# A change to a kernel

A Trainium2 kernel in raw Bass. Each change is traced through the code before it is run; then its result is given, and at the end why.

## The inputs

From the reference program:

~~~python
D_MODEL = 1024
BATCH = 1
SEQ = 256
DEPTH = 2
DEC_BATCH = 8
DEC_SEQ = 4
PAST_LEN = 1024
PAGE_SIZE = 128
HEAD_DIM = 64
N_HEADS = D_MODEL // HEAD_DIM
H_SB = N_HEADS // 2
H_MOBA = N_HEADS - H_SB
MOBA_BLOCK = 256
MOBA_TOPK = 3
NSA_HQ = N_HEADS
NSA_HKV = 4
NSA_GROUP = NSA_HQ // NSA_HKV
CMP_BLOCK = 32
CMP_STRIDE = 16
CMP_HIDDEN = 256
SLC_BLOCK = 64
SLC_TOPK = 16
WINDOW = 512
D_FF = ((8 * D_MODEL + 3 * 256 - 1) // (3 * 256)) * 256
ROPE_THETA = 10000.0
NORM_EPS = 1e-6
SB_QBLOCK = 128
GATHER_QBLOCK = 16
N_EVEN = (DEPTH + 1) // 2
N_ODD = DEPTH // 2
EVEN_IN = 3 * N_HEADS * HEAD_DIM
ODD_IN = NSA_HQ * HEAD_DIM + 6 * NSA_HKV * HEAD_DIM + 3 * NSA_HQ
NEG_BIG = -1e30
FORCE_SCORE = 1e9
kernel_name = 'hybrid_stickbreak_moba_nsa_step'
_drawn_inputs = setup_inputs
def setup_inputs(seed: int = 0) -> dict:
    key = jax.random.key(seed)
    ks = jax.random.split(key, 24)
    n_pages = PAST_LEN // PAGE_SIZE
    n_pool = (5 * DEC_BATCH * n_pages + 3) // 4
    win_eff = min(WINDOW, PAST_LEN)
    f32 = jnp.float32
    def nrm(k, shape, scale=1.0):
        return jax.random.normal(k, shape, f32) * scale
    def gain(k, shape):
        return 1.0 + 0.02 * jax.random.normal(k, shape, f32)
    page_table = jax.random.permutation(ks[0], n_pool)[:DEC_BATCH * n_pages].reshape(DEC_BATCH, n_pages).astype(jnp.int32)
    return {
        'x_prompt': nrm(ks[1], (BATCH, SEQ, D_MODEL)),
        'x_sample': nrm(ks[2], (DEC_BATCH, DEC_SEQ, D_MODEL)),
        'cache_kv0': nrm(ks[3], (N_EVEN, n_pool, PAGE_SIZE, 2, N_HEADS, HEAD_DIM)),
        'cache_kv1': nrm(ks[4], (N_ODD, n_pool, PAGE_SIZE, 4, NSA_HKV, HEAD_DIM)),
        'state_win': nrm(ks[5], (N_ODD, DEC_BATCH, win_eff, 2, NSA_HKV, HEAD_DIM)),
        'page_table': page_table,
        'g_mix0': gain(ks[6], (N_EVEN, D_MODEL)),
        'w_in0': nrm(ks[7], (N_EVEN, D_MODEL, EVEN_IN), D_MODEL ** -0.5),
        'g_q0': gain(ks[8], (N_EVEN, HEAD_DIM)),
        'g_k0': gain(ks[9], (N_EVEN, HEAD_DIM)),
        'w_out0': nrm(ks[10], (N_EVEN, N_HEADS * HEAD_DIM, D_MODEL), (N_HEADS * HEAD_DIM) ** -0.5),
        'g_mix1': gain(ks[11], (N_ODD, D_MODEL)),
        'w_in1': nrm(ks[12], (N_ODD, D_MODEL, ODD_IN), D_MODEL ** -0.5),
        'g_q1': gain(ks[13], (N_ODD, HEAD_DIM)),
        'g_k1': gain(ks[14], (N_ODD, 3, HEAD_DIM)),
        'cmp_pe': nrm(ks[15], (N_ODD, 2, CMP_BLOCK, HEAD_DIM), 0.1),
        'cmp_w1': nrm(ks[16], (N_ODD, 2, CMP_BLOCK * HEAD_DIM, CMP_HIDDEN), (CMP_BLOCK * HEAD_DIM) ** -0.5),
        'cmp_w2': nrm(ks[17], (N_ODD, 2, CMP_HIDDEN, HEAD_DIM), CMP_HIDDEN ** -0.5),
        'w_out1': nrm(ks[18], (N_ODD, NSA_HQ * HEAD_DIM, D_MODEL), (NSA_HQ * HEAD_DIM) ** -0.5),
        'g_ffn': gain(ks[19], (DEPTH, D_MODEL)),
        'w_gu': nrm(ks[20], (DEPTH, D_MODEL, 2 * D_FF), D_MODEL ** -0.5),
        'w_down': nrm(ks[21], (DEPTH, D_FF, D_MODEL), D_FF ** -0.5),
    }
def setup_inputs(seed=0):
    import zlib
    import numpy as np
    out = dict(_drawn_inputs(seed))
    spreads = {}
    factors = {'g_mix0': 2.722,
     'g_q0': 8.0,
     'g_k0': 5.224,
     'g_mix1': 2.819,
     'g_q1': 8.0,
     'g_k1': 4.141,
     'g_ffn': 2.985,
     'cmp_pe': 4.449}
    for name, (base, spread) in spreads.items():
        noise = np.random.default_rng([zlib.crc32(name.encode()), seed]).standard_normal(out[name].shape)
        drawn = base * np.exp(spread * noise) if base else spread * noise
        out[name] = __import__('jax').numpy.asarray(drawn.astype(out[name].dtype))
    for name, factor in factors.items():
        out[name] = (out[name] * factor).astype(out[name].dtype)
    return out
~~~

## The kernel

This version passes the check below. Parts that the changes do not touch are left out, as marked.

~~~python
from contextlib import ExitStack
import concourse.bass as bass
from concourse import mybir
import numpy as np
F32 = mybir.dt.float32
I32 = mybir.dt.int32
ALU = mybir.AluOpType
ACT = mybir.ActivationFunctionType
AX = mybir.AxisListType.X
P = 128
D = 1024
KD = D // P
TP, NB, NQ = 256, 8, 4
TS = NB * NQ
T = TP + TS
PAST, PAGE = 1024, 128
NPG = PAST // PAGE
HD, NH, NKV = 64, 16, 4
# ... lines 19 to 33 left out
SLOTS = 3
# ... lines 35 to 39 left out
PRODUCTS = (0, 3, 1, 2)
GATE_ORDER = (1, 2, 0)
GU_STEPS = FT // 2
GU_ORDER = (1, 2, 3, 5, 6, 7, 4)
# ... lines 44 to 49 stand in the diff
    c["ident"] = np.eye(P)
    c["mean"] = np.full((P, P), 1.0 / D)
    r = np.arange(P)
    same = (r[:, None] // 16 == r[None, :] // 16) & (r[:, None] % 4 == r[None, :] % 4)
# ... lines 54 to 71 left out
    for name, per in (("0", 32), ("1", 64)):
        ok, past = [], []
        for g in range(NB * per // P):
            b = g * (P // per) + q // per
            ok.append((tok // NQ == b) & (tok % NQ <= q % NQ))
            past.append((tok // NQ == b) & (tok % NQ < q % NQ))
# ... lines 78 to 90 left out
def trunk(nc, off, x_prompt, x_sample, cache_kv0, cache_kv1, state_win, page_table, w_in0, w_out0, w_in1, w_out1,
# ... lines 92 to 94 left out
    with ctx:
        def sb(name, cols, dt=F32, rows=P):
            return ctx.enter_context(nc.sbuf_tensor(name, [rows, cols], dt))
        def sem(name):
            return ctx.enter_context(nc.semaphore(name))
        hT = sb("hT", KD * T)[:].rearrange("p (k t) -> p k t", t=T)
        xT = sb("xT", KD * T)[:].rearrange("p (k t) -> p k t", t=T)
        oT = xT
# ... lines 103 to 106 left out
        proj_t = sb("proj", 3 * N0)
        proj = proj_t[:].rearrange("p (t n) -> p t n", t=3)
# ... lines 109 to 117 left out
        qT = sb("qT", KD * T)[:].rearrange("p (k t) -> p k t", t=T)
        kT = sb("kT", KD * T)[:].rearrange("p (k t) -> p k t", t=T)
# ... lines 120 to 122 left out
        actT = big[:, 0:FT * T].rearrange("p (f t) -> p f t", t=T)
# ... lines 124 to 130 left out
        R = sb("rows", 4 * RW)[:].rearrange("p (r n) -> p r n", r=4)
        pq = sb("pq", 2944)
        qb0 = pq[:, 0:2048].rearrange("p (b i c) -> p b i c", b=NB, i=8)
        PT0 = qT.rearrange("p k t -> p (k t)").rearrange("p (y c n) -> p y c n", y=2, c=9)
        qb1 = pq[:, 0:1024].rearrange("p (b i c) -> p b i c", b=NB, i=2)
        PT1 = pq[:, 1024:2944].rearrange("p (j n) -> p j n", j=15)
        KR = [x.rearrange("p (h o n) -> p h o n", h=NKV, o=8)
              for x in (kT.rearrange("p k t -> p (k t)")[:, 0:2048], pq[:, 0:2048])]
# ... lines 139 to 144 stand in the diff
                proj_t[:, 3 * N0 - HK * HT:3 * N0]]
        tsum = [x.rearrange("p (k n) -> p k n", k=HK) for x in tsum]
        hidp = pq[:, 2304:2304 + 4 * 64].rearrange("p (j n) -> p j n", j=4)
        hid_rows = pq[:, 1024:1024 + 2 * CH].rearrange("p (k n) -> p k n", k=2)
        kc = sb("kc", NB * 2 * NCS)[:].rearrange("p (b i n) -> p b i n", b=NB, i=2)
        vc = sb("vc", NB * KVW)[:].rearrange("p (b n) -> p b n", b=NB)
# ... lines 151 to 159 left out
        rst = R[:, 3, 0:T]
        smp_t = sb("smp", 2 * P)
        smp = smp_t[:].rearrange("p (b n) -> p b n", b=2)
        pages = sb("pages", NB * NPG, I32, 1)
# ... lines 164 to 169 left out
        ps = [ctx.enter_context(nc.psum_tensor(f"ps{i}", [P, 512], F32)) for i in range(8)]
# ... lines 171 to 175 left out
        def rep(ap, axis, n):
            a = ap.unsqueeze(axis)
            shape = list(a.shape)
            shape[axis] = n
            return a.broadcast_to(shape)
        s_gain, s_io, s_const, s_kv, s_out, s_w1 = (sem(n) for n in ("s_gain", "s_io", "s_const", "s_kv", "s_out", "s_w1"))
        s_slot = [sem(f"s_slot{i}") for i in range(SLOTS)]
        s_half = [sem(f"s_half{i}") for i in range(SLOTS)]
        s_slot.append(sem("s_slot3"))
        s_half.append(sem("s_half3"))
# ... lines 186 to 198 left out
        a_te, a_pv, a_oe = [sem(f"pkept{i}") for i in L2], [sem(f"pvdone{i}") for i in L2], [sem(f"pokept{i}") for i in L2]
# ... lines 200 to 206 left out
        v_t, v_e = [sem(f"o_turned{i}") for i in L2], [sem(f"o_kept{i}") for i in L2]
        i_m, i_e, i_w, i_p = sem("cmp_max"), sem("cmp_exp"), sem("cmp_probs"), sem("importance")
        i_r = sem("importance_read")
        c_b, c_x, c_h, c_he, c_w, c_we = (sem(n) for n in ("cmp_weights_summed", "cmp_data_summed", "cmp_hidden", "cmp_silu", "cmp_out", "cmp_kept"))
        c_a, c_y, s_w2 = sem("cmp_doubled"), sem("cmp_combined"), sem("cmp_last_weights")
        c_g = sem("cmp_second_data_summed")
        p_h, p_he, p_w, p_we = (sem(n) for n in ("pcmp_hidden", "pcmp_silu", "pcmp_out", "pcmp_kept"))
# ... lines 214 to 219 stand in the diff
        NUX, NUW, NDW, NDX = 6, 4 * (GU_STEPS - 1), 16, 7
        d_p, d_e = [sem(f"down_done{i}") for i in L2], [sem(f"down_added{i}") for i in L2]
        d_w, d_x = sem("down_weights_summed"), sem("act_summed")
        ch = sem("vector_chain")
# ... lines 224 to 242 left out
        plan = []
        for i, n in enumerate(IN_ORDER[0]):
            plan.append((("in", 0, n), in_p[0], 3 * (i + 1)))
        plan.insert(1, (("late",), None, 0))
        for cc in range(16):
            plan.append((("k0", cc), k_p[0], 8 * (cc + 1)))
            if cc == 2:
                plan.append((("w1r", 0), None, 0))
# ... lines 251 to 253 left out
        def value_steps(n):
            bp, quarter = n // 4, n % 4
            steps.append(("v", bp, quarter))
            if quarter == 3:
                steps.append(("pick", bp))
                if bp >= 1:
                    steps.append(("back", bp - 1))
# ... lines 261 to 263 left out
        steps.append(("sums", 0))
        value_steps(2)
        for i in range(64):
            kp, a = i // 8, i % 8
            ta = a - (kp == 0)
            if kp < 7 and 0 <= ta < 4:
                steps.append(("turned", kp + 1, 2 * ta))
            if a == 3 and kp >= 1:
                steps.append(("second", kp - 1))
            steps.append(("product", i, 0))
            if kp < 7 and 0 <= ta < 4:
                steps.append(("turned", kp + 1, 2 * ta + 1))
            steps.append(("product", i, 1))
            if 20 <= i < 26:
                steps.append(("weights", i - 20))
            if i in V_AFTER:
                value_steps(V_AFTER[i])
            if i == 60:
                steps.append(("back", 3))
        at = {s: n for n, s in enumerate(steps)}
# ... lines 284 to 286 left out
        for step in steps:
# ... lines 288 to 290 left out
                entry, when = (("cmp", step[1]), k_p[1], 8 * (step[1] + 1)), at[("turned", step[1], 7)]
            else:
                continue
            plan.append(entry)
# ... lines 295 to 301 stand in the diff
                last = (1, 2)[n % 2], (1, 4)[n % 2]
                done = max(DOWN_ORDER[n // 2].index(x) for x in last) + 1
                plan.append((("down", l, n), d_p[l], 7 * (n // 2) + done))
        ffn_plan(0)
        for i, n in enumerate(IN_ORDER[1]):
            plan.append((("in", 1, n), in_p[1], 3 * (i + 1)))
        plan.append((("w1", 0), p_h, 1))
        plan.append((("w1", 1), p_h, 3))
# ... lines 310 to 315 left out
        for kind, b in order:
            plan.append(((kind, b),) + ((k_p[2], 6 * (b + 1)) if kind == "k1" else (v_c[1], 2 * (b // 2) + 2)))
        ffn_plan(1)
        place, landed, fill = {}, {}, [0] * SLOTS
        landed_half, fill_half = {}, [0] * SLOTS
        ringed = [e for e in plan if e[2]]
# ... lines 322 to 326 left out
        fill, fill_half = fill + [0], fill_half + [0]
        for i, e in enumerate(wide[:first_slim] + slim + wide[first_slim:]):
# ... lines 329 to 332 left out
            fill[s] += 16 * n_dmas(e[0])
            place[e[0]], landed[e[0]] = s, fill[s]
# ... lines 335 to 349 left out
        def take(eng, *name):
            s = place[name]
            eng.wait_ge(s_slot[s], landed[name])
            if name in landed_half:
                eng.wait_ge(s_half[s], landed_half[name])
            return narrow[:, s, :] if name[0] in ("k1", "v1") else ring[:, s, :]
        def gu_weights(eng, l, n):
            s = take(eng, "gu", l, n).rearrange("p (h k y j c) -> p h k y j c", h=2, k=4, y=2, j=2)
            q = {(j, kh): s[:, kh, :, :, j, :] for j in range(2) for kh in range(2)}
            b = gsum[n % 2]
# ... lines 360 to 365 stand in the diff
            return {1: q[0, 0], 2: q[0, 1], 4: q[1, 1], 0: q[1, 0],
                    5: dsum[0], 6: dsum[1], 7: dsum[2], 3: dsum[3]}
        def down_out(cg):
            b = ((0, 1, 2), (3, 4, 5))[cg % 2]
            return {x: ps[b[n // 3]][:, (n % 3) * HT:(n % 3 + 1) * HT] for n, x in enumerate(DOWN_ORDER[cg])}
        def page(eng, b, pg):
            return bass.ds(eng.value_load(pages[0:1, b * NPG + pg:b * NPG + pg + 1], min_val=0,
# ... lines 373 to 381 left out
        def chunk_pair(x, s):
            return ((x[0], x[2], ALU.subtract), (x[1], x[2], ALU.add), (x[2], x[1], ALU.subtract), (x[1], x[3], ALU.subtract))[s]
        def cmp_out(u, si, n):
            return ps[2 * (u % 2) + si // 2][:, (si % 2) * 169:(si % 2) * 169 + n]
        def kept_k1(eng, b, i):
            if b % 2 == 0 and i % 2 == 1:
                eng.wait_ge(k_d[2], 3 * (b // 2) + i // 2 + 1)
            else:
                eng.wait_ge(k_a[2], 9 * (b // 2) + (3 + i + 1 if b % 2 else i // 2 + 1))
        block = ctx.enter_context(nc.Block())
        @block.sync
        def _(sp):
# ... lines 394 to 405 left out
            for name, _, _ in plan:
# ... lines 407 to 410 left out
                if kind == "w1r":
                    sp.wait_ge(t_p[0], 12)
                    sp.wait_ge(s_kv, 48)
# ... lines 414 to 480 left out
        def _(pe):
            mm = nc.tensor.matmul
            def turn(out, in_, rows=P):
                return nc.tensor.transpose(out, in_, C("ident", 0, rows, rows))
            def fill(bank, n, w=512):
                for _ in range(n):
                    mm(bank[:, 0:w], C("ident"), ct[:, 0:w], start=True, stop=True)
# ... lines 488 to 501 left out
            def mean_cols(i):
                pe.wait_ge(n_ac, i + 1)
                mm(ps[7][:, 0:T], C("mean"), sqT[:, 0, :], start=True, stop=True).then_inc(n_ps, 1)
# ... lines 505 to 549 left out
            def prompt0():
                def scores(j):
# ... lines 552 to 560 left out
                    for e in range(2):
                        mm(s[e][:, P:3 * P], q[e][:, P:2 * P], k[e][:, 0:2 * P], start=True, stop=True).then_inc(a_s[0], 1)
# ... lines 563 to 569 left out
                def values(j):
                    pe.wait_ge(a_te[0], 2 * j + 2)
                    if j >= 2:
                        pe.wait_ge(a_oe[0], j - 1)
# ... lines 574 to 582 left out
                for j in range(NH // 2 + 1):
# ... lines 584 to 587 left out
                    if j < NH // 2:
                        if j >= 2:
                            pe.wait_ge(a_oe[0], j - 1)
# ... lines 591 to 594 left out
            def decode_k0():
                pe.wait_ge(qb_d[0], 1)
                for cc in range(17):
                    if cc < 16:
                        src = take(pe, "k0", cc)
                    for pp in range(4):
                        for p in range(2 * pp, 2 * pp + 2) if cc < 16 else ():
# ... lines 602 to 604 left out
                            elif i == 0:
                                pe.wait_ge(a_oe[0], 8)
# ... lines 607 to 609 left out
                        if cc >= 1:
# ... lines 611 to 618 left out
                            for p in range(2 * pp, 2 * pp + 2):
                                for bl in range(4):
                                    last = mm(ps[(p // 4) * 2 + pg // 4][32 * bl:32 * bl + 32, (pg % 4) * P:(pg % 4 + 1) * P],
# ... lines 622 to 626 left out
                    if cc == 8 or cc == 16:
# ... lines 628 to 630 left out
                        for p in range(8):
                            for bl in range(4):
                                last = mm(ps[4][32 * bl:32 * bl + 32, (p // 4) * 32:(p // 4) * 32 + 32], qb0[:, 4 * g + bl, p, :],
                                          kT[:, p, TP:T], start=p % 4 == 0, stop=p % 4 == 3)
                        last.then_inc(k_n[0], 1)
            def turn_o(l, i):
                pe.wait_ge(v_x[l], i + 1)
                if i >= 1:
                    pe.wait_ge(v_e[l], i)
# ... lines 640 to 657 left out
            def values0(bp, quarter):
                if quarter == 0 and bp >= 1:
                    pe.wait_ge(v_x[0], bp)
                src = take(pe, "v0", bp, quarter)
                for r in range(2):
                    c = quarter * 2 + r
                    for b2 in range(2):
                        q = 32 * (2 * (bp % 2) + b2)
                        for y in range(2):
                            lo = b2 * 64 + y * 32
                            a = (b2 * 2 + r) * D + y * 512
                            last = mm(ps[5][lo:lo + 32, :], PT0[:, y, c, q:q + 32], src[:, a:a + 512], start=c == 0, stop=False)
                if quarter == 3:
                    for b2 in range(2):
                        q = 32 * (2 * (bp % 2) + b2)
                        for y in range(2):
                            lo = b2 * 64 + y * 32
                            last = mm(ps[5][lo:lo + 32, :], PT0[0:TS, y, 8, q:q + 32],
                                      proj[0:TS, 2, 2 * D + y * 512:2 * D + (y + 1) * 512], start=False, stop=True)
                last.then_inc(v_c[0], 1)
            def turn_y(bank, t, j):
                pe.wait_ge(d_e[1], 4 * (j + 1))
# ... lines 680 to 685 stand in the diff
                    for j in range(4):
                        i = n * 4 + j
                        if i >= 4:
                            pe.wait_ge(o_e[l], i - 3)
                        for k in range(KD):
                            last = mm(ps[4 + j][:, 0:T], src[:, k, j * P:(j + 1) * P], oT[:, k, :], start=k == 0, stop=k == KD - 1)
                        last.then_inc(o_p[l], 1)
                    if (l, n) == (0, 0):
                        second(7)
            def ffn(l):
                src = take(pe, "gu", l, 0).rearrange("p (k n) -> p k n", k=8)
                for j in range(2):
                    for y in range(2):
                        for k in range(KD):
                            if j == 0 and y == 0:
                                pe.wait_ge(n_x[2 * l + 1], k + 1)
                            last = mm(ps[3 * j + y][:, 0:T], src[:, k, y * 256 + j * P:y * 256 + (j + 1) * P],
# ... lines 703 to 706 left out
                rhs = {1: xT[:, 0:4, 0:HT], 2: xT[:, 4:8, 0:HT], 3: xT[:, 4:8, HT:T],
                       5: gtsum[:, 0], 6: gtsum[:, 1], 7: gtsum[:, 2], 4: gtsum[:, 3]}
                need_t = {1: 1, 2: 1, 3: 2, 5: 3, 7: 4, 6: 5, 4: 6}
                for n in range(1, GU_STEPS):
                    lhs = gu_weights(pe, l, n)
                    for y in range(2):
# ... lines 713 to 717 left out
                        for x in GU_ORDER:
# ... lines 719 to 722 left out
                            for k in range(4):
                                last = mm(out[x], lhs[x][:, k, y, :], rhs[x][:, k, :], start=k == 0, stop=k == 3)
                        last.then_inc(u_p[l], 1)
                for cg in range(4):
                    if (l, cg) == (1, 3):
                        for t in range(2):
                            turn_y(ps[6 + t], t, 0)
                    down(l, cg)
            def down(l, cg):
                lhs, out = down_weights(pe, l, cg), down_out(cg)
                act = [[actT[:, kh * HK:(kh + 1) * HK, t * HT:(t + 1) * HT] for t in range(2)] for kh in range(2)]
                rhs = {1: act[0][0], 2: act[1][0], 3: act[1][1], 4: tsum[3], 5: tsum[0], 6: tsum[1], 7: tsum[2]}
                need_t = {5: 1, 7: 5, 6: 6, 4: 7}
                if cg == 0:
                    pe.wait_ge(u_g[l], GU_STEPS + 1)
                    pe.wait_ge(u_e[l], HK // 2 + 1)
                elif cg == 1:
                    pe.wait_ge(u_u[l], GU_STEPS + 1)
                else:
                    pe.wait_ge(d_e[l], 2 * (cg - 1))
                for x in DOWN_ORDER[cg]:
                    if x in DOWN_SUMS:
                        pe.wait_ge(d_w, NDW * l + 4 * cg + DOWN_SUMS[x] + 1)
                    if x in need_t and cg == 0:
                        pe.wait_ge(d_x, NDX * l + need_t[x])
                    for k in range(HK):
                        if cg == 0 and x == 2 and k in (0, HK - 2):
                            pe.wait_ge(u_e[l], GU_STEPS - 1 if k == 0 else GU_STEPS)
                        last = mm(out[x], lhs[x][:, k, :], rhs[x][:, k, :], start=k == 0, stop=k == HK - 1)
                    last.then_inc(d_p[l], 1)
            def second(kp):
# ... lines 754 to 756 left out
                if backs_before[kp]:
                    pe.wait_ge(v_e[0], backs_before[kp])
# ... lines 759 to 836 left out
            def compress_prompt():
                NW = NKV * 16 - 1
                def products(k, lo, hi):
# ... lines 840 to 875 left out
            def prompt1():
# ... lines 877 to 893 left out
                def values(j):
                    pe.wait_ge(a_te[1], 4 * j + 4)
                    if j >= 1:
                        pe.wait_ge(a_oe[1], j)
# ... lines 898 to 932 left out
            def compressed_and_new(g):
                if g >= 1:
                    pe.wait_ge(r_ps[1], g)
                for b2 in range(2):
                    b, lo = 2 * g + b2, 64 * b2
# ... lines 938 to 960 left out
            def importance(g):
                pe.wait_ge(i_w, g + 1)
                if g >= 3:
                    pe.wait_ge(v_e[1], g - 2)
                mm(ps[4][:, 0:64], C("group"), R[:, 2, (g % 2) * 256:(g % 2) * 256 + 64], start=True, stop=True).then_inc(i_p, 1)
# ... lines 966 to 1009 left out
            for step in steps:
                if step[0] == "weights":
                    if step[1] == 0:
                        pe.wait_ge(c_we, 2)
                        pe.wait_ge(v_e[0], 1)
# ... lines 1015 to 1017 left out
                elif step[0] == "v":
                    if step[1:] in ((1, 1), (1, 2)):
                        fill(ps[7], 2)
# ... lines 1021 to 1023 left out
                elif step[0] == "turned":
                    if step == ("turned", 0, 0):
# ... lines 1026 to 1028 left out
                        fill(ps[6], 7)
# ... lines 1030 to 1034 left out
            pe.wait_ge(a_oe[0], 8)
            pe.wait_ge(v_e[0], 4)
            pe.wait_ge(c_we, NB - 1)
            pe.wait_ge(k_a[1], 64)
            project_out(0)
            pe.wait_ge(c_we, NB)
# ... lines 1041 to 1046 left out
            pe.wait_ge(a_oe[1], 8)
            pe.wait_ge(qb_d[1], 1)
            compressed_and_new(0)
            for b in range(2):
                src = take(pe, "k1", b)
# ... lines 1052 to 1054 left out
            for g in range(4):
                if g < 3:
                    src = take(pe, "k1", 2 * g + 2)
# ... lines 1058 to 1065 left out
                if g == 0:
                    fill(ps[5], 2)
                if g < 3:
                    compressed_and_new(g + 1)
                    src = take(pe, "k1", 2 * g + 3)
                    for i in range(6):
                        turn_k1(src, 2 * g + 3, i)
                if g == 3:
                    pe.wait_ge(r_ps[1], 4)
                    fill(ps[0], 1)
                turn_weights1(g)
                if g < 3:
                    importance(g + 1)
# ... lines 1079 to 1088 stand in the diff
            turn_y(ps[2], 2, 0)
            turn_y(ps[3], 2, 1)
        @block.scalar
        def _(act):
# ... lines 1093 to 1095 left out
            for j in range(2):
                for t in range(3):
                    act.wait_ge(io_t, 3 * j + t + 1)
                    v = ps[2 * t + j][:, :].rearrange("p (i n) -> p i n", i=4)
                    copy(hT[:, 4 * j:4 * j + 4, t * P:t * P + WT[t]], v[:, :, 0:WT[t]]).then_inc(x_e, 1)
            def squares(i, ready):
                for k in range(KD):
                    act.wait_ge(ready, k + 1 if i else 6)
                    f(sqT[:, k, :], hT[:, k, :], ACT.Square).then_inc(n_sq[i], 1)
            def project_in(l):
                def roots(pos):
                    h0 = 0
                    for gi, (n, _, H, _) in enumerate(ROPED[l]):
# ... lines 1109 to 1116 left out
                for i, n in enumerate(IN_ORDER[l]):
# ... lines 1118 to 1138 left out
            def keep_qk(l, which):
                for i in which:
# ... lines 1141 to 1157 left out
                    else:
                        last = copy(kT[:, 0:4, TP:T], v[:, :, 0:TS])
                    last.then_inc(t_e[l], 1)
            def prompt0():
# ... lines 1162 to 1180 left out
                def keep_out(h):
                    if h % 2 == 1:
                        act.wait_ge(a_pv[0], h + 1)
                        copy(oT[:, h // 2, 0:TP], ps[4 + (h // 2) % 2][:, 0:TP]).then_inc(a_oe[0], 1)
# ... lines 1185 to 1218 left out
            def keep_o(l, i):
# ... lines 1220 to 1225 left out
                last.then_inc(v_e[l], 1)
# ... lines 1227 to 1237 left out
            def ffn(l):
                act.wait_ge(n_rc, 2 * l + 2)
                f(rst, R[:, 3, T:2 * T], ACT.Sqrt).then_inc(n_rs, 1)
                for n in range(GU_STEPS):
# ... lines 1242 to 1244 left out
                    f(R[:, 1, 0:2 * T], R[:, 0, 0:2 * T], ACT.Silu).then_inc(u_a[l], 1)
# ... lines 1246 to 1282 left out
            def prompt1():
# ... lines 1284 to 1304 left out
                def keep_out(h):
                    if h % 2 == 1:
                        act.wait_ge(a_pv[1], h + 1)
                        copy(oT[:, h // 2, 0:TP], ps[7][:, 0:TP]).then_inc(a_oe[1], 1)
# ... lines 1309 to 1414 left out
            act.wait_ge(s_kv, 48 + 16 * 5 + 16 * NB)
# ... lines 1416 to 1420 left out
        def _(dve):
            v = nc.vector
            chained = [0]
            def link(ins):
                chained[0] += 1
                ins.then_inc(ch, 1)
                dve.wait_ge(ch, chained[0])
# ... lines 1428 to 1441 left out
            def norm_cols(i):
                dve.wait_ge(n_ps, i + 1)
                link(ts(R[:, 3, T:2 * T], ps[7][:, 0:T], EPS, None, ALU.add))
                v.reciprocal(R[:, 3, T:2 * T], R[:, 3, T:2 * T]).then_inc(n_rc, 1)
# ... lines 1446 to 1524 left out
            def keep_k0(lo, hi):
                for cc in range(lo, hi):
# ... lines 1527 to 1569 left out
            def pick(l, i):
                H = (8, NKV)[l]
                dve.wait_ge(v_c[l], (4 * (i + 1), 2 * (i + 1))[l])
                if i >= 2:
                    dve.wait_ge(v_t[l], i - 1)
                A = R[:, 2, 512:512 + H * HD]
# ... lines 1576 to 1581 stand in the diff
                        keep_second(7)
                    dve.wait_ge(o_p[l], i + 1)
                    tt(hT[:, i, :], hT[:, i, :], ps[4 + i % 4][:, 0:T], ALU.add).then_inc(o_e[l], 1)
            def ffn(l):
                def sum_gu(n):
# ... lines 1587 to 1589 left out
                    ops = ((5, w[0], w[4], ALU.add), (6, w[5], w[1], ALU.subtract), (7, w[1], w[0], ALU.subtract),
                           (3, w[2], w[6], ALU.subtract))
                    for m, (x, a, b, op) in enumerate(ops):
# ... lines 1593 to 1595 left out
                def scale(j):
                    dve.wait_ge(u_p[l], j + 1)
                    tt(R[:, 0, j * T:(j + 1) * T], ps[3 * j][:, 0:T], rst, ALU.mult).then_inc(u_g[l], 1)
                    tt(R[:, 2, j * T:(j + 1) * T], ps[3 * j + 1][:, 0:T], rst, ALU.mult).then_inc(u_u[l], 1)
                def norm_x():
                    r = R[:, 3, 0:T]
                    for t in range(2):
                        x = xT[:, :, t * HT:(t + 1) * HT]
                        tt(x, x2T[:, :, t * HT:(t + 1) * HT], rep(r[:, t * HT:(t + 1) * HT], 1, KD), ALU.mult).then_inc(u_x, 1)
                    dve.wait_ge(u_x, NUX * l + 2)
                    b = [[xT[:, 4 * kh:4 * kh + 4, t * HT:(t + 1) * HT] for t in range(2)] for kh in range(2)]
                    t = [gtsum[:, i] for i in range(4)]
                    tt(t[0], b[0][1], b[0][0], ALU.subtract).then_inc(u_x, 1)
                    tt(t[2], b[1][1], b[0][1], ALU.subtract).then_inc(u_x, 1)
                    dve.wait_ge(u_x, NUX * l + 3)
                    tt(t[1], b[1][1], t[0], ALU.subtract).then_inc(u_x, 1)
                    dve.wait_ge(u_x, NUX * l + 5)
                    tt(t[3], b[1][0], t[1], ALU.subtract).then_inc(u_x, 1)
                def add_gu(n, y):
                    m = gu_out(y)
                    c = R[:, 2 * y, 0:2 * T].rearrange("p (j t n) -> p j t n", j=2, t=2)
                    u2, u3, u4 = (R[:, r, 576:576 + HT] for r in range(3))
# ... lines 1618 to 1622 left out
                    link(v.tensor_copy(u2, m[1]))
                    tt(c[:, 0, 0, :], u2, m[2], ALU.add)
                    link(tt(u2, u2, m[6], ALU.add))
                    tt(u4, u2, m[5], ALU.add)
                    link(tt(u3, u2, m[7], ALU.add))
                    tt(c[:, 0, 1, :], u4, m[3], ALU.add)
                    tt(c[:, 1, 1, :], u3, m[5], ALU.add)
                    tt(c[:, 1, 0, :], u3, m[4], ALU.add).then_inc((u_g, u_u)[y][l], 1)
                sum_squares(2 * l + 1)
                if l == 1:
                    dve.wait_ge(s_kv, 48 + 16 * 5 + 16 * NB)
# ... lines 1634 to 1638 left out
                act = [[actT[:, kh * HK:(kh + 1) * HK, t * HT:(t + 1) * HT] for t in range(2)] for kh in range(2)]
                def sum_act(lo, hi):
                    a = [[x[:, lo:hi, :] for x in row] for row in act]
                    t = [x[:, lo:hi, :] for x in tsum]
                    dve.wait_ge(u_e[l], (HK + hi) // 2)
                    tt(t[2], a[1][1], a[0][1], ALU.subtract).then_inc(d_x, 1)
                    tt(t[1], a[1][1], t[0], ALU.subtract).then_inc(d_x, 1)
                    dve.wait_ge(d_x, NDX * l + (3 if lo == 0 else 6))
                    tt(t[3], a[1][0], t[1], ALU.subtract).then_inc(d_x, 1)
                def sum_weights(cg, lo=0, hi=4):
                    w = down_weights(dve, l, cg)
                    ops = ((5, w[0], w[4], ALU.add), (6, w[5], w[1], ALU.subtract), (7, w[1], w[0], ALU.subtract),
                           (3, w[2], w[6], ALU.subtract))
                    for n, (x, a, b, op) in tuple(enumerate(ops))[lo:hi]:
                        if cg >= 1:
                            dve.wait_ge(d_p[l], 7 * (cg - 1) + DOWN_ORDER[cg - 1].index(x) + 1)
                        if x in (6, 3):
                            dve.wait_ge(d_w, NDW * l + 4 * cg + n - (0 if x == 6 else 1))
                        tt(w[x], a, b, op).then_inc(d_w, 1)
                def add_down(cg):
                    m, last = down_out(cg), DOWN_ORDER[cg][-1]
                    u2, u3, u4 = (R[:, r, 576:576 + HT] for r in range(3))
                    h0a, h0b = hT[:, 2 * cg, 0:HT], hT[:, 2 * cg, HT:T]
                    h1, h1a, h1b = hT[:, 2 * cg + 1, :], hT[:, 2 * cg + 1, 0:HT], hT[:, 2 * cg + 1, HT:T]
                    h1 = h1.rearrange("p (t n) -> p t n", t=2)
                    dve.wait_ge(d_p[l], 7 * cg + 3)
# ... lines 1665 to 1667 left out
                    dve.wait_ge(d_p[l], 7 * cg + 6)
# ... lines 1669 to 1674 left out
                    if last == 3:
                        dve.wait_ge(d_p[l], 7 * cg + 7)
                        tt(h0b, h0b, m[3], ALU.add).then_inc(d_e[l], 1)
                    else:
                        tt(h0b, h0b, m[3], ALU.add).then_inc(d_e[l], 1)
                        dve.wait_ge(d_p[l], 7 * cg + 7)
                    tt(h1a, h1a, m[4], ALU.add).then_inc(d_e[l], 1)
                for n in range(1, GU_STEPS):
# ... lines 1683 to 1689 left out
                    if n == 6:
                        dve.wait_ge(u_e[l], HK // 2 + 1)
                        tt(tsum[0], act[0][1], act[0][0], ALU.subtract).then_inc(d_x, 1)
# ... lines 1693 to 1709 left out
            def sum_chunks(kp, si):
# ... lines 1711 to 1720 left out
                if p == 0:
                    lo, hi = (pec[:, k * 16 + 8 * e:k * 16 + 8 * e + 8].unsqueeze(2) for e in range(2))
                    last = ts(X[:, :, 168:169], lo if s == 0 else hi, -1.0 if s == 2 else 1.0, None, ALU.mult)
                last.then_inc(c_x, 1)
            def sum_w1(k, hf=0):
# ... lines 1726 to 1739 left out
                tt(total(1, 8), part(0, 4), part(1, 4), ALU.subtract).then_inc(c_b, 1)
            def combine(u):
# ... lines 1742 to 1754 left out
                tt(yc[:, 0:n, 2], s, twice[:, 1, 0:n], ALU.subtract).then_inc(c_y, 1)
# ... lines 1756 to 1764 left out
            def prompt1():
# ... lines 1766 to 1807 left out
                def shift_compressed():
# ... lines 1809 to 1815 left out
                    tt(Wc, Wc, rep(stat, 3, NCP), ALU.subtract).then_inc(m_m, 1)
                def weigh_compressed():
# ... lines 1818 to 1822 left out
                    tt(Wc, Wc, rep(stat, 3, NCP), ALU.mult).then_inc(m_w, 1)
# ... lines 1824 to 1885 left out
            for k in range(KD):
                if k % 4 == 0:
                    dve.wait_ge(x_e, 3 * (k // 4 + 1))
                ts(xT[:, k, :], hT[:, k, :], gc[:, k:k + 1], None, ALU.mult).then_inc(n_x[0], 1)
# ... lines 1890 to 1930 left out
            project_out(0)
# ... lines 1932 to 1939 left out
            for g in range(4):
                if g < 3:
                    keep_k1(2 * g + 2)
                rows1(g)
                if g >= 1:
                    pick(1, g - 1)
# ... lines 1946 to 1953 stand in the diff
            v.tensor_copy(proj[:, 1, 512:1024], ps[1][:, :]).then_inc(y_d, 1)
            dve.wait_ge(io_t, 12)
            v.tensor_copy(proj[0:TS, 2, 512:1024], ps[3][0:TS, :]).then_inc(y_d, 1)
        @block.gpsimd
        def _(pool):
# ... lines 1959 to 1962 left out
            def spread(l):
                for i, n in enumerate(IN_ORDER[l]):
# ... lines 1965 to 1981 left out
            def scale_by_gain(i, dst, ready):
                for k in range(KD):
                    pool.wait_ge(ready, k + 1)
                    nc.gpsimd.tensor_scalar(dst[:, k, :], hT[:, k, :], gc[:, i * KD + k:i * KD + k + 1], None,
                                            ALU.mult).then_inc(n_x[i], 1)
            def gate_up(l):
                for n in range(GU_STEPS):
                    pool.wait_ge(u_a[l], n + 1)
                    pool.wait_ge(u_u[l], n + 2)
                    nc.gpsimd.tensor_tensor(big[:, 2 * T * n:2 * T * (n + 1)], R[:, 1, 0:2 * T], R[:, 2, 0:2 * T],
# ... lines 1992 to 1997 left out
            for t in range(2):
                pool.dma_start(kv[t], proj[:, t, D:N0]).then_inc(s_kv, 16)
            pool.dma_start(kv0_sample[0].rearrange("b q two h d -> (b q) (two h d)"), proj[0:TS, 2, D:N0]).then_inc(s_kv, 16)
            pool.wait_ge(t_e[0], 12)
            pool.wait_ge(qb_z[0], 1)
            for p in range(8):
                for e in range(2):
                    h = 2 * (p % 4) + e
                    last = nc.gpsimd.tensor_copy(qb0[e * 64:e * 64 + 64, :, p, h * NQ:(h + 1) * NQ],
                                                 qT[e * 64:e * 64 + 64, p, TP:T].rearrange("p (b q) -> p b q", q=NQ))
            last.then_inc(qb_d[0], 1)
            for b in range(NB):
# ... lines 2010 to 2020 left out
            scale_by_gain(1, x2T, o_e[0])
# ... lines 2022 to 2028 left out
            for t in range(2):
                rows = slice(t * P, (t + 1) * P)
                pool.dma_start(kv1_prompt[0, 0, rows].rearrange("p k h d -> p (k h d)"), proj[:, t, NQ1:NQ1 + 4 * KVW]).then_inc(s_kv, 16)
                pool.dma_start(win_prompt[0, 0, rows].rearrange("p k h d -> p (k h d)"), proj[:, t, NQ1 + 4 * KVW:NQ1 + 6 * KVW]).then_inc(s_kv, 16)
            pool.dma_start(kv1_sample[0].rearrange("b q k h d -> (b q) (k h d)"), proj[0:TS, 2, NQ1:NQ1 + 4 * KVW]).then_inc(s_kv, 16)
            for b in range(NB):
                pool.dma_start(flat_win[b, WIN - NQ:WIN, :], proj[b * NQ:(b + 1) * NQ, 2, NQ1 + 4 * KVW:NQ1 + 6 * KVW]).then_inc(s_kv, 16)
# ... lines 2036 to 2039 left out
            pool.wait_ge(g_d, 16 * NB)
# ... lines 2041 to 2063 left out
            pool.wait_ge(s_out, 16 * NB)
            pool.wait_ge(s_kv, 48 + 16 * 5 + 16 * NB)
# ... lines 2066 to 2069 left out
def kernel(**inputs):
# ... lines 2071 to 2082 left out
    args = [nc.dram_tensor("in_" + n, a.shape, mybir.dt.from_np(a.dtype), kind="ExternalInput").ap() for n, a in arrays.items()]
    args += [nc.dram_tensor(f"out_{i}", s, F32, kind="ExternalOutput").ap() for i, s in enumerate(_OUTS)]
    args.append(nc.dram_tensor("gate_scratch", (NB, NH, NQ, 3), F32, kind="Internal").ap())
# ... lines 2086 to 2088 left out
~~~

## The check

Each version is built for the chip and then run in the instruction-level simulator with its race detector on. The run must end, and the outputs must be finite and agree with the reference within bounds. A version can fail by a data race, a semaphore race, a deadlock, NaN or inf, wrong values, a read of memory that it has not written, or a refusal by the build. The simulator fills memory that was never written with NaN and refuses most reads of bytes that still belong to an earlier tile.

## Change 1, to the kernel above

~~~diff
--- before.py
+++ after.py
@@ -44,6 +44,7 @@
 GU_SUMS = {5: 0, 6: 1, 7: 2, 3: 3}
 DOWN_ORDER = ((1, 5, 2, 6, 7, 3, 4), (1, 2, 4, 5, 6, 7, 3), (1, 2, 4, 5, 6, 7, 3), (1, 2, 5, 6, 7, 3, 4))
 DOWN_SUMS = {5: 0, 6: 1, 7: 2, 3: 3}
+OUT_ORDER = (1, 2, 5, 6, 7, 3, 4)
 HK, HT = FT // 2, T // 2
 def constants():
     c = {}
@@ -139,6 +140,8 @@
         yc = pq[:, 2048:2048 + 507].rearrange("p (n r) -> p n r", r=3)
         half_sum = [pq[:, a:a + 169] for a in (2560, 2732)]
         gsum = [proj_t[:, b * 4096:(b + 1) * 4096].rearrange("p (i k y n) -> p i k y n", i=4, k=4, y=2) for b in range(2)]
+        osum = [proj_t[:, b * 2048:(b + 1) * 2048].rearrange("p (i k n) -> p i k n", i=4, k=4) for b in range(2)]
+        otsum = proj_t[:, 4096:4096 + 16 * HT].rearrange("p (i k n) -> p i k n", i=4, k=4)
         gtsum = kT.rearrange("p k t -> p (k t)").rearrange("p (i k n) -> p i k n", i=4, k=4)
         dsum = [proj_t[:, a:a + HK * P].rearrange("p (k n) -> p k n", k=HK) for a in (4096, 4096 + HK * P, 0, HK * P)]
         tsum = [big[:, FT * T:FT * T + HK * HT], qT.rearrange("p k t -> p (k t)")[:, 0:HK * HT], pq[:, 0:HK * HT],
@@ -214,6 +217,7 @@
         m_s, m_m, m_e, m_w = (sem(n) for n in ("pcs_scores", "pcs_shifted", "pcs_exp", "pcs_weights"))
         m_t, m_k, m_v = sem("pcs_turned"), sem("pcs_kept"), sem("pcmp_values_spread")
         g_s, g_d, g_l, g_p = sem("gates_done"), sem("gates_stored"), sem("gates_rows"), sem("gates_prompt")
+        o_w, o_s = sem("out_weights_summed"), sem("out_inputs_summed")
         o_p, o_e = [sem(f"out_done{i}") for i in L2], [sem(f"out_added{i}") for i in L2]
         u_p, u_g, u_u, u_a, u_e = ([sem(f"{n}{i}") for i in L2] for n in ("gu_done", "g_summed", "u_summed", "silu_done", "act_kept"))
         u_x, u_w = sem("ffn_x_summed"), sem("gu_weights_summed")
@@ -295,7 +299,7 @@
             freed_at.append(when)
         def ffn_plan(l):
             for n in range(2):
-                plan.append((("out", l, n), o_p[l], 4 * (n + 1)))
+                plan.append((("out", l, n), o_p[l], (4, 14)[l] * (n + 1)))
             for n in range(FT // 2):
                 plan.append((("gu", l, n), u_p[l], 2 * (n + 1)))
             for n in range(8):
@@ -360,6 +364,13 @@
             return {1: q[0, 0], 2: q[0, 1], 4: q[1, 1], 0: q[1, 0], 5: b[:, 0], 6: b[:, 1], 7: b[:, 2], 3: b[:, 3]}
         def gu_out(y):
             return {x: ps[3 * y + n // 3][:, (n % 3) * HT:(n % 3 + 1) * HT] for n, x in enumerate(GU_ORDER)}
+        def out_weights(eng, cg):
+            s = take(eng, "out", 1, cg // 2).rearrange("p (h k c j n) -> p h k c j n", h=2, k=4, c=2, j=2)
+            q = {(j, kh): s[:, kh, :, cg % 2, j, :] for j in range(2) for kh in range(2)}
+            b = osum[cg % 2]
+            return {1: q[0, 0], 2: q[0, 1], 4: q[1, 1], 0: q[1, 0], 5: b[:, 0], 6: b[:, 1], 7: b[:, 2], 3: b[:, 3]}
+        def out_out(cg):
+            return {x: ps[3 * (cg % 2) + n // 3][:, (n % 3) * HT:(n % 3 + 1) * HT] for n, x in enumerate(OUT_ORDER)}
         def down_weights(eng, l, cg):
             s = [take(eng, "down", l, 2 * cg + kh)[:, 0:HK * 256].rearrange("p (k n) -> p k n", k=HK) for kh in range(2)]
             q = {(j, kh): s[kh][:, :, j * P:(j + 1) * P] for j in range(2) for kh in range(2)}
@@ -680,6 +691,18 @@
                 for i in range(4):
                     last = turn(bank[0:WT[t], i * P:(i + 1) * P], hT[:, 4 * j + i, t * P:t * P + WT[t]])
                 last.then_inc(io_t, 1)
+            def project_pair(cg, products):
+                lhs, out = out_weights(pe, cg), out_out(cg)
+                o = [[oT[:, 4 * kh:4 * kh + 4, t * HT:(t + 1) * HT] for t in range(2)] for kh in range(2)]
+                rhs = {1: o[0][0], 2: o[1][0], 3: o[1][1], 5: otsum[:, 0], 6: otsum[:, 1], 7: otsum[:, 2], 4: otsum[:, 3]}
+                for x in products:
+                    if x in (5, 6, 7, 3):
+                        pe.wait_ge(o_w, 4 * cg + {5: 1, 6: 2, 7: 3, 3: 4}[x])
+                    if cg == 0 and x in (5, 6, 7, 4):
+                        pe.wait_ge(o_s, {5: 1, 6: 2, 7: 3, 4: 4}[x])
+                    for k in range(4):
+                        last = mm(out[x], lhs[x][:, k, :], rhs[x][:, k, :], start=k == 0, stop=k == 3)
+                    last.then_inc(o_p[1], 1)
             def project_out(l):
                 for n in range(2):
                     src = take(pe, "out", l, n).rearrange("p (k n) -> p k n", k=8)
@@ -1079,10 +1102,15 @@
                 if g >= 1:
                     turn_o(1, g - 1)
             values1(3)
-            fill(ps[0], 1)
+            project_pair(0, OUT_ORDER[0:2])
             turn_o(1, 3)
             pe.wait_ge(v_e[1], 4)
-            project_out(1)
+            project_pair(0, OUT_ORDER[2:])
+            for cg in range(1, 4):
+                if cg >= 2:
+                    pe.wait_ge(o_e[1], 2 * (cg - 1))
+                project_pair(cg, OUT_ORDER)
+            pe.wait_ge(o_e[1], 6)
             ffn(1)
             turn_y(ps[0], 0, 1)
             turn_y(ps[1], 1, 1)
@@ -1576,6 +1604,54 @@
                 link(tt(A.rearrange("p (h d) -> p h d", h=H), ps[5][:, 0:H * HD].rearrange("p (h d) -> p h d", h=H),
                         rep(C(f"head{l}"), 2, HD), ALU.mult))
                 v.reduce_sum(osm[:, i % 2, :], A.rearrange("p (h d) -> p d h", h=H), AX).then_inc(v_x[l], 1)
+            def sum_out(cg, lo=0, hi=4):
+                w = out_weights(dve, cg)
+                if cg >= 2:
+                    dve.wait_ge(o_p[1], 7 * (cg - 1))
+                ops = ((5, w[0], w[4], ALU.add), (6, w[5], w[1], ALU.subtract), (7, w[1], w[0], ALU.subtract),
+                       (3, w[2], w[6], ALU.subtract))
+                for n, (x, a, b, op) in tuple(enumerate(ops))[lo:hi]:
+                    if x in (6, 3):
+                        dve.wait_ge(o_w, 4 * cg + n - (0 if x == 6 else 1))
+                    tt(w[x], a, b, op).then_inc(o_w, 1)
+            def add_out(cg):
+                m = out_out(cg)
+                u2, u3, u4 = (R[:, r, 576:576 + HT] for r in range(3))
+                h0a, h0b = hT[:, 2 * cg, 0:HT], hT[:, 2 * cg, HT:T]
+                h1, h1a, h1b = hT[:, 2 * cg + 1, :], hT[:, 2 * cg + 1, 0:HT], hT[:, 2 * cg + 1, HT:T]
+                h1 = h1.rearrange("p (t n) -> p t n", t=2)
+                dve.wait_ge(o_p[1], 7 * cg + 3)
+                v.tensor_copy(u2, m[1])
+                link(tt(h0a, h0a, m[1], ALU.add))
+                tt(h0a, h0a, m[2], ALU.add)
+                dve.wait_ge(o_p[1], 7 * cg + 6)
+                link(tt(u2, u2, m[6], ALU.add))
+                tt(u4, u2, m[5], ALU.add)
+                tt(u3, u2, m[7], ALU.add)
+                link(tt(h1b, h1b, m[5], ALU.add))
+                tt(h0b, h0b, u4, ALU.add)
+                link(tt(h1, h1, rep(u3, 1, 2), ALU.add))
+                tt(h0b, h0b, m[3], ALU.add).then_inc(o_e[1], 1)
+                dve.wait_ge(o_p[1], 7 * cg + 7)
+                tt(h1a, h1a, m[4], ALU.add).then_inc(o_e[1], 1)
+            def project_pairs():
+                o = [[oT[:, 4 * kh:4 * kh + 4, t * HT:(t + 1) * HT] for t in range(2)] for kh in range(2)]
+                t = [otsum[:, i] for i in range(4)]
+                dve.wait_ge(a_oe[1], 8)
+                dve.wait_ge(v_e[1], 4)
+                tt(t[0], o[0][1], o[0][0], ALU.subtract).then_inc(o_s, 1)
+                dve.wait_ge(o_s, 1)
+                tt(t[1], o[1][1], t[0], ALU.subtract).then_inc(o_s, 1)
+                sum_out(0, 2, 3)
+                tt(t[2], o[1][1], o[0][1], ALU.subtract).then_inc(o_s, 1)
+                sum_out(0, 3, 4)
+                dve.wait_ge(o_s, 2)
+                tt(t[3], o[1][0], t[1], ALU.subtract).then_inc(o_s, 1)
+                sum_out(1)
+                for cg in range(4):
+                    add_out(cg)
+                    if cg < 2:
+                        sum_out(cg + 2)
             def project_out(l):
                 for i in range(KD):
                     if (l, i) == (0, 4):
@@ -1946,8 +2022,10 @@
                 if g < 3:
                     cmp_rows(g + 1)
                     select(g + 1)
+            dve.wait_ge(s_kv, 48 + 16 * 5 + 16 * NB)
+            sum_out(0, 0, 2)
             pick(1, 3)
-            project_out(1)
+            project_pairs()
             ffn(1)
             dve.wait_ge(s_kv, 48 + 16 * 5 + 16 * NB)
             dve.wait_ge(io_t, 10)
~~~

### Trace

1. Hunks, in diff order.
 - `OUT_ORDER` added.
 - `osum[b]` covers proj_t columns 0:2048 and 2048:4096. `otsum` covers 4096:6400.
 - Semaphores `o_w` and `o_s` added.
 - The release of ("out",1,n) becomes o_p[1] ≥ 14(n+1).
 - `out_weights` and `out_out` added (banks 0-2 or 3-5).
 - PE: `project_pair`. The call order around `turn_o(1, 3)` changes, and `fill(ps[0], 1)` is removed.
 - DVE: `sum_out`, `add_out`, `project_pairs`. A wait on s_kv comes before `sum_out(0, 0, 2)`.

2. Shapes. D_FF = 11·256 = 2816, so FT = 22 and HK = 11; T = 288 and HT = 144. The slot view (h k c j n) is 2·4·2·2·128 = 4096 columns, the same 8×512 that `project_out` reads. The column block is 4(cg//2) + 2(cg%2) + j = 2cg + j, matching hT[2cg] and hT[2cg+1]. `osum` is 4·4·128 = 2048. `otsum` is 16·144 = 2304 and ends at 6400, below 9216. PSUM holds 3·144 = 432 columns per bank, below 512.

3. Algebra. Let S = W10+W11. The weights are 5:S, 6:S−W00, 7:W00−W10, 3:W01−S+W00, 4:W11. The inputs are 5:a01−a00, 6:a11−a01+a00, 7:a11−a01, 3:a11, 4:a10−(a11−a01+a00).
 - m1+m2 = W00a00+W01a10.
 - m1+m6+m5+m3 = W00a01+W01a11.
 - m1+m6+m7+m5 = W10a01+W11a11.
 - m1+m6+m7+m4 = W10a00+W11a10.
 `add_out` adds exactly these to h0a, h0b, h1b and h1a.

4. Does `sum_out` order its own reads after its writes? For cg 0, op 5 makes o_w 1. Op 6 waits for 4·0+1−0 = 1. Op 7 reads only ring bytes and makes 3. Op 3 waits for 3−1 = 2, the increment of op 6. For cg 3 the waits are 13 and 14. PE waits 4cg+1 to 4cg+4 in the same numbering. The split calls (0,2), (2,3), (3,4) keep the order 5, 6, 7, 3.

5. Input sums: t0 makes o_s 1, t1 waits for 1 and makes 2, t2 makes 3, and t3 waits for 2 and makes 4. PE's map {5:1, 6:2, 7:3, 4:4} agrees. Only cg 0 waits, and later cgs follow it on the same queue.

6. Is oT complete for the two early products? They read oT tokens 0:144, all prompt. PE has passed `pe.wait_ge(a_oe[1], 8)`. Sample tokens 256:288 lie only in the second half, read after `pe.wait_ge(v_e[1], 4)`. DVE waits for both semaphores before its sums.

7. Is bank 0 free for products 1 and 2? The old line at this place, `fill(ps[0], 1)`, wrote all 512 columns, after r_ps[1] ≥ 4 and `values1(3)`. The new write covers less of the same bank at the same point. The bank of `turn_o` is left out. `importance` writes ps[4] and at g=3 waits for v_e[1] ≥ 1, which points to bank 4. Banks 1 to 5 are written only after v_e[1] = 4. That value follows `pick(1, 3)` and its ps[5] reads through v_x.

8. Bank collisions in `add_out`. Order (1,2,5 | 6,7,3 | 4) fills b0, b1, b2. At o_p = 7cg+3, b0 is finished and PE is past it. At 7cg+6, b1 is finished, m3 included as the sixth product. At +7, b2 is finished. cg 2 waits for o_e[1] ≥ 2 and cg 3 for ≥ 4, so each bank set was read out by the add two earlier. Groups within a bank run one after another; a clear of has_written bits does not clear data, as the Trainium skill's PSUM page states, so finished neighbours stay.

9. DVE chain in `add_out`. The Vector engine page warns that queue order does not make a read-after-write safe. The u2 copy precedes a `link`, which waits on a later instruction of a strict FIFO. u2+=m6 is linked before u4 and u3 read it. The linked h1b add covers u4 and u3. The linked h1 add covers the first h0b add before m3 is added. h1a follows the linked h1. h0a+=m2 follows the link on h0a+=m1. Each op has at most one PSUM input. u4's bytes (row 2, 576:720) lie in `pick`'s A, whose reduction ended before v_e[1] = 4.

10. Do the consumers of o_e[1] still see correct blocks? `scale_by_gain` and `squares` wait for k+1. Value 2cg+1 rides on the last write of hT[2cg]. Value 2cg+2 rides on that of hT[2cg+1]. The total is 8, as before.

11. Reuse of osum. `sum_out(2)` overwrites osum[0] after o_p ≥ 7, and `sum_out(3)` osum[1] after 14. The layer-1 gsum[1], columns 4096:8192, overlaps otsum. `ffn(1)` on DVE comes after `add_out(3)`, which waited for o_p = 28, all products. The xT rewrite in `norm_x` is closed by the same wait.

12. Were the proj bytes still in use? The added s_kv wait is 48+80+128 = 256, every kv DMA. PE's new-token values sit in slice t=2 beyond column 6144+1024, above 6400. The prompt's PE reads ended before the decode rows that DVE has consumed. Could sqT or x2T alias proj? Their definitions are left out. `norm_x` reads x2T, 2304 columns, around writes of gsum, which fills 0:8192 and leaves 1024. For sqT the printed lines give only a weak sign.

13. Ring slots. The slot of out,1,0 is refilled at o_p[1] = 14, after the last product of cg 1, whose product 3 waited for DVE's last weight read. At 28 the same holds for out,1,1. Refill increments cannot meet DVE's `take` early, since the release depends on that `sum_out`. The layer-0 count stays 4.

14. Could the early `sum_out(0, 0, 2)` deadlock? It needs the slot landed. Earlier occupants are released by PE's k_p[2] or v_c[1], at most 8, from `values1(3)`. DVE's `rows1(3)` and `pick(1, 2)` come before the new call, so PE can reach that value. Products 1 and 2 need no DVE sum. `turn_o(1, 3)` needs v_x from `pick(1, 3)`, which comes before `project_pairs`. No cycle appears.

15. Start of PE's `ffn(1)`. Waiting for o_e[1] ≥ 6 frees banks 0 and 1. The k=7 product of j=0, y=0 waits for n_x[3] = 8, hence o_e[1] = 8, so `add_out(3)` has left banks 3 and 4 before j=1.

16. Weighing. No printed line gives a fault. The riskiest access is the early write of bank 0, closed by the removed full-bank fill at the same place. Next is the early use of proj_t, closed by the s_kv wait. What remains is hidden aliasing of sqT, the bank of `turn_o`, and the semaphore count. The forecast is a pass.

Verdict before the run: it passes the check (chance of passing: 86 in 100).

### Result

The version passed the check.

## Why change 1 passed

A near version failed with a data race:

~~~text
PsumBankConflict: PSUM bank conflict (core 0): PE WRITE(ps0) and the earlier DVE READ(ps0) both use PSUM bank 0, partitions 0-31, and nothing orders them: the earlier instruction is DVE instruction #1397 and engine PE is only synchronized with DVE instructions through #1390.
Prior Instruction I-15128 : DVE TensorTensor out=[dt.float32@hT_set+1584:[[2304, 128], [1, 144]]] in=[dt.float32@hT_set+1584:[[2304, 128], [1, 144]], dt.float32@ps0_set+288:[[512, 128], [1, 144]]] op=AluOpType.add  update:S[vector_chain]++1
[cut]
~~~

From that version to this one:

~~~diff
--- before.py
+++ after.py
@@ -1111,4 +1111,5 @@
                     pe.wait_ge(o_e[1], 2 * (cg - 1))
                 project_pair(cg, OUT_ORDER)
+            pe.wait_ge(o_e[1], 6)
             ffn(1)
             turn_y(ps[0], 0, 1)
~~~

The easiest break is the hand-over of bank 0 from the output projection to `ffn(1)`. `out_out(2)` places products 1, 2 and 5 in `ps[0]`, and `add_out(2)` reads them on the Vector engine. `ffn(1)` on PE then starts by writing `ps[3 * j + y]` with j = 0, y = 0, again bank 0.

Inside the pair loop the last wait on the adds is `pe.wait_ge(o_e[1], 2 * (cg - 1))` at cg 3, value 4, which covers only `add_out(1)`. The `o_w` waits that follow in `project_pair(3, OUT_ORDER)` reach only `sum_out(3)`, which DVE also runs before `add_out(2)`. The first FFN matmul has only `n_x[2 * l + 1]` ≥ 1, which is no proof of block 5.

The added `pe.wait_ge(o_e[1], 6)` is met by the last add of `add_out(2)`, behind every bank 0 read. The near version lacks it. Its message names `hT_set+1584` = 5·288 + 144, the second half of block 5, and `ps0_set+288`, product 5: this is `link(tt(h1b, h1b, m[5], ALU.add))` of cg 2.

The deciding rule, in the message and in the PSUM page of the Trainium skill, is that two engines must not touch one bank and quadrant unordered. For cg 3, banks 3 and 4 are reached only after the k = 7 wait for `n_x[3]` = 8.

On a chip. No chip run of this version is shown, and a pass in the simulator leaves that open.

The trace in hindsight. The forecast was right. Step 15 decided it: it names `o_e[1]` ≥ 6 as what frees banks 0 and 1, and the near run shows the need for it at bank 0. Step 16 nevertheless ranks the early bank 0 write and the use of proj_t as riskier and does not list this wait. Step 15's "hence o_e[1] = 8" rests on the left-out call that passes the semaphore to `scale_by_gain` for i = 3. Steps 7 and 12 leave open the bank of `turn_o` and the place of sqT; the pass settles both for the simulator only.

To carry over. When a new stage alternates between two PSUM bank sets, check the first write of the next stage against the last reads of both sets, since the waits inside the loop cover only the add two trips earlier.
